# A change to a kernel

A Trainium2 kernel in raw Bass. Each change is traced through the code before it is run; then its result is given, and at the end why.

## The inputs

From the reference program:

~~~python
D_MODEL = 1024
BATCH = 1
SEQ = 1024
DEPTH = 1
DEC_BATCH = 1
DEC_SEQ = 32
PAST_LEN = 1024
CHUNK = 64
SSM_WIDTH = D_MODEL // 2
SSM_GROUP_CH = 16
SSM_GROUPS = SSM_WIDTH // SSM_GROUP_CH
SSM_STATE = 64
POOL_WIDTH = D_MODEL // 2
POOL_WINDOWS = (2, 4, 8, 16)
POOL_GROUPS = len(POOL_WINDOWS)
POOL_GROUP_CH = POOL_WIDTH // POOL_GROUPS
POOL_OUT_CH = D_MODEL // POOL_GROUPS
POOL_HIST = max(POOL_WINDOWS) - 1
IN_WIDTH = SSM_WIDTH + POOL_WIDTH + 2 * D_MODEL
D_FF = -(-8 * D_MODEL // (3 * 256)) * 256
RMS_EPS = 1e-6
A_RE_MAX = -1e-4
kernel_name = "s5_pool_gated_hybrid_stream_step"
~~~

The reference program's inputs, by name, type and shape:

~~~text
x_prompt: float32 [1, 1024, 1024]
x_sample: float32 [1, 32, 1024]
state_ssm_re: float32 [1, 1, 32, 64]
state_ssm_im: float32 [1, 1, 32, 64]
state_pool: float32 [1, 1, 15, 512]
g_mix: float32 [1, 1024]
w_in: float32 [1, 1024, 3072]
ssm_a_re: float32 [1, 32, 64]
ssm_a_im: float32 [1, 32, 64]
ssm_log_dt: float32 [1, 32]
ssm_b_re: float32 [1, 32, 64, 16]
ssm_b_im: float32 [1, 32, 64, 16]
ssm_c_re: float32 [1, 32, 16, 64]
ssm_c_im: float32 [1, 32, 16, 64]
ssm_d: float32 [1, 32, 16]
w_glu_a: float32 [1, 512, 1024]
w_glu_b: float32 [1, 512, 1024]
pool_w: float32 [1, 4, 128, 256]
pool_scale: float32 [1, 1024]
w_out: float32 [1, 1024, 1024]
g_ffn: float32 [1, 1024]
w_ffn_gate: float32 [1, 1024, 2816]
w_ffn_up: float32 [1, 1024, 2816]
w_ffn_down: float32 [1, 2816, 1024]
g_final: float32 [1024]
~~~

## The kernel

This version passes the check below. Parts that the changes do not touch are left out, as marked.

~~~python
from contextlib import ExitStack
import numpy as np
import concourse.bass as bass
from concourse import mybir
from concourse.alu_op_type import AluOpType as ALU
F32 = mybir.dt.float32
F32R = mybir.dt.float32r
I32 = mybir.dt.int32
ACT = mybir.ActivationFunctionType
ds = bass.ds
P = 128
D = 1024
SEQ, DEC = 1024, 32
T = SEQ + DEC
KD = D // P
BLK = T // 3
TT = -(-T // P)
W_SSM = W_POOL = D // 2
# ... lines 19 to 33 left out
SLAB = 8 * P
GELU_C = 2.0 * 0.7978845608028654
GELU_S = 0.044715 ** 0.5
# ... lines 37 to 47 left out
HALF = T // 2
# ... lines 49 to 55 left out
CHUNKS = ((0, 384), (384, 384), (768, 288))
def hybrid_layer(nc, t_in, t_out):
    ctx = ExitStack()
    with ctx:
# ... lines 60 to 64 left out
        def sem(name):
            return ctx.enter_context(nc.semaphore(name))
# ... lines 67 to 69 left out
        gains = sb("gains", [P, 4, KD])
        stage = sb("stage", [P, 2, SLAB])
        w_hi = sb("w_hi", [P, 2, SLAB], F32R)
        w_lo = sb("w_lo", [P, 2, SLAB], F32R)
# ... lines 74 to 85 left out
        x_hi = sb("x_hi", [P, KD, T], F32R, base)
# ... lines 87 to 96 left out
        (xs,) = overlay(("xs", [P, KD, T], F32))
# ... lines 98 to 148 left out
        _, op_hi, pair_y = overlay(("pad30", [P, hg_at], F32), ("op_hi", [P, 28, HALF], F32R), ("pair_y", [P, 2, SLAB], F32))
        _, f2_hi, f2_lo, w2_hi, _, w2_lo = overlay(
            ("pad31", [P, hg_at], F32), ("f2_hi", [P, 2, T], F32R), ("f2_lo", [P, 2, T], F32R),
            ("w2_hi", [P, 2, SLAB], F32R), ("pad32", [P, 2 * T - 2 * SLAB], F32), ("w2_lo", [P, 2, SLAB], F32R))
        (diag2,) = overlay(("diag2", [P, TT, P], F32))
        _, diag3 = overlay(("pad23", [P, 4 * T], F32), ("diag3", [P, 3, P], F32))
        psum = ctx.enter_context(nc.psum_tensor("psum", [P, 8, 512], F32))
        bank_a, bank_b, aux = psum[:, 0:3, :], psum[:, 3:6, :], psum[:, 6:8, :]
        A3, B3 = bank_a[:, :, 0:BLK], bank_b[:, :, 0:BLK]
# ... lines 158 to 161 left out
        def last_bank(i):
            c = CHUNKS[i // KD][1]
            return (bank_a if i % 6 < 3 else bank_b)[:, i % 3, 0:c]
        def chunk(buf, i):
            c0, c = CHUNKS[i // KD]
            return buf[:, i % KD, c0:c0 + c]
# ... lines 168 to 176 left out
            if j in (T3, B22):
                return [(buf_b[:, 4 * (j - T3):4 * (j - T3) + 4, :], 0)]
            return [(buf_a[:, 4 * j:4 * j + 4, :], 0)]
        def op_tile(j, k):
            ap, k0 = [h for h in halves(low_a, low_b, j) if h[1] <= k][-1]
            return op_hi[:, 4 * j + k, :], ap[:, k - k0, :]
        def raw_tile(j, k):
            ap, k0 = [h for h in halves(raw_a, raw_b, j) if h[1] <= k][-1]
            return ap[:, k - k0, :]
        def couple(q):
            return psum[:, 2 * q:2 * q + 2, 0:HB]
        def b2(ap):
            return ap.rearrange("p (b t) -> p b t", b=2)
        sum2 = a8pow[:, :, :, :].rearrange("p a s q -> p (a s q)")
        pair_x = stage
        pairs_at = (pair_x, pair_y)
        w_hi4 = w_hi[:, :, :].rearrange("p s (h c) -> p (s h) c", h=2)
        w_lo4 = w_lo[:, :, :].rearrange("p s (h c) -> p (s h) c", h=2)
        part_s, part_u = part[:, 0, :], part[:, 1, :]
        part_5, part_g = rstd_row[:, 0:HALF], rstd_row[:, HALF:T]
        def raw_piece(st, m, h):
            return pairs_at[st][:, m, h * PIECE:(h + 1) * PIECE]
        def product_raw(st, i):
            return (raw_piece(st, 0, 0), sum1[:, :], sum2, raw_piece(st, 0, 1), raw_piece(st, 0, 0), raw_piece(st, 0, 1),
                    raw_piece(st, 1, 1))[i]
        def quarter(q):
            return {C11: (0, 0), C12: (0, 1), C21: (1, 0), C22: (1, 1)}[q]
        def at_quarter(buf, q):
            m, h = quarter(q)
            return buf[:, m, h * HALF:(h + 1) * HALF]
        def fb(i, par):
            return 36 * i + (14 + 18 * par)
        def pb(i, par):
            return 44 * i + (14 + 22 * par)
        def gate_pair(i, par):
            return 4 * i + (2 + 2 * par)
        FB_END, PB_END = fb(N_LOOP, 0), pb(N_LOOP, 0)
        UP_END = 2 * FCH - 3
        def b3(ap):
            return ap.rearrange("p (b t) -> p b t", b=3)
        consts_in, inv_in, prm_in, gains_in = sem("consts_in"), sem("inv_in"), sem("prm_in"), sem("gains_in")
        bc_in, first_half = sem("bc_in"), sem("first_half")
        second_in = [sem("second_in0"), sem("second_in1")]
        xs_in = [sem(f"xs_in{k}") for k in range(KD)]
        x_in = [sem(f"x_in{i}") for i in range(TT)]
        stage_in = [sem("stage_in0"), sem("stage_in1")]
        hi_ready, lo_ready = sem("hi_ready"), sem("lo_ready")
        tile_done, evac_done = sem("tile_done"), sem("evac_done")
        ones_ready, dve_step = sem("ones_ready"), sem("dve_step")
        x_squared, x_hi_ready, x_lo_ready = sem("x_squared"), sem("x_hi_ready"), sem("x_lo_ready")
        ms_ready, root_ready, diag_ready, row_ready, row_used = (
            sem("ms_ready"), sem("root_ready"), sem("diag_ready"), sem("row_ready"), sem("row_used"))
        u_scaled, pool_out = sem("u_scaled"), sem("pool_out")
        angle_ready, sine_ready = sem("angle_ready"), sem("sine_ready")
        ca_ready, wt_ready, k_turn, k_evac, w_turn, w_evac = (
            sem("ca_ready"), sem("wt_ready"), sem("k_turn"), sem("k_evac"), sem("w_turn"), sem("w_evac"))
        to_zero, k_ready, to_in = sem("to_zero"), sem("k_ready"), sem("to_in")
        ut_out, u_in = sem("ut_out"), sem("u_in")
        pooled_ready, pooled_hi, pooled_lo = sem("pooled_ready"), sem("pooled_hi"), sem("pooled_lo")
        gate_out, gate_in = [sem("gate_out0"), sem("gate_out1")], [sem("gate_in0"), sem("gate_in1")]
        gp_sig, mp_out = sem("gp_sig"), [sem("mp_out0"), sem("mp_out1")]
        s_stacked, ca_stacked = sem("s_stacked"), sem("ca_stacked")
        v_turn, v_evac, s_ready, y_turn, y_evac, st_evac = (
            sem("v_turn"), sem("v_evac"), sem("s_ready"), sem("y_turn"), sem("y_evac"), sem("st_evac"))
        y_out_dram, yt_in = sem("y_out_dram"), [sem(f"yt_in{n}") for n in range(KS)]
        y_sq, y_arg, y_sig, y_val, y_hi_ready, y_lo_ready = (
            sem("y_sq"), sem("y_arg"), sem("y_sig"), sem("y_val"), sem("y_hi_ready"), sem("y_lo_ready"))
        gs_sig, b_sig, mp_in, merged_ready, m_hi_ready, m_lo_ready = (
            sem("gs_sig"), sem("b_sig"), [sem("mp_in0"), sem("mp_in1")], sem("merged_ready"),
            sem("m_hi_ready"), sem("m_lo_ready"))
        ss_turned, hg_hi_ready, hg_lo_ready, sq_ready, sq_used = (
            sem("ss_turned"), sem("hg_hi_ready"), sem("hg_lo_ready"), sem("sq_ready"), sem("sq_used"))
        fs_ready, fh_ready, f_hi_ready, f_lo_ready = (
            sem("fs_ready"), sem("fh_ready"), sem("f_hi_ready"), sem("f_lo_ready"))
        norm_ready, t1_ready, t2_ready, t3_ready, t4_ready = (
            sem("norm_ready"), sem("t1_ready"), sem("t2_ready"), sem("t3_ready"), sem("t4_ready"))
        op_hi_ready, op_lo_ready = sem("op_hi_ready"), sem("op_lo_ready")
        pair_in, sums_ready = [sem("pair_in0"), sem("pair_in1")], sem("sums_ready")
        piece_hi, piece_lo = sem("piece_hi"), sem("piece_lo")
        prod_done, copied, c_taken, down_added = sem("prod_done"), sem("copied"), sem("c_taken"), sem("down_added")
        sig_ready, sig_used, q_ready, q_hi, q_lo = (
            sem("sig_ready"), sem("sig_used"), sem("q_ready"), sem("q_hi"), sem("q_lo"))
        y_scaled, y_stored = sem("y_scaled"), sem("y_stored")
        small_out = sem("small_out")
        xt_in = [sem(f"xt_in{k}") for k in range(KD)]
        w_in = t_in["w_in"][0].rearrange("(k p) n -> p k n", p=P)
        w_a = t_in["w_glu_a"][0].rearrange("(k p) n -> p k n", p=P)
        w_b = t_in["w_glu_b"][0].rearrange("(k p) n -> p k n", p=P)
        w_o = t_in["w_out"][0].rearrange("(k p) n -> p k n", p=P)
        w_g = t_in["w_ffn_gate"][0].rearrange("(k p) n -> p k n", p=P)
        w_u = t_in["w_ffn_up"][0].rearrange("(k p) n -> p k n", p=P)
        w_d = t_in["w_ffn_down"][0].rearrange("(k p) n -> p k n", p=P)
        pool_w = t_in["pool_w"][0]
        xT = t_in["x_turned"]
        u_dram = nc.dram_tensor("u_scratch", [W_SSM, L, NCG], F32).ap()
        y_dram = nc.dram_tensor("y_scratch", [W_SSM, L, NCG], F32).ap()
        gate_dram = nc.dram_tensor("gate_scratch", [D, T], F32).ap()
        mp_dram = nc.dram_tensor("mp_scratch", [D, T], F32).ap()
        x_p, x_s = t_in["x_prompt"][0], t_in["x_sample"][0]
        def tok(tt):
            return min(P, T - tt * P)
        def slab3(slot):
            return stage[:, slot, :].rearrange("p (k n) -> p k n", n=P)
        def spill_mp(sp, g):
            for r in range(2):
                n = 2 * g + r
                sp.wait_ge(evac_done, T_POOL + 5 * g + 4 + r)
                sp.dma_start(mp_dram[n * P:(n + 1) * P, :], gate_t[:, r, :]).then_inc(mp_out[r], 16)
        block = ctx.enter_context(nc.Block())
        @block.sync
        def _(sp):
            def slab(s, slot, pieces):
                if not (isinstance(s, int) and s < 2):
                    sp.wait_ge(lo_ready, s - 1)
                for i, (dst, src) in enumerate(pieces):
                    sp.dma_start(dst, src).then_inc(stage_in[slot], 16)
            def load_xs(k):
                sp.dma_start(xs[:, k, :], xT[k * P:(k + 1) * P, :]).then_inc(xs_in[k], 16)
            def load_x(tt):
                src = x_p[tt * P:(tt + 1) * P, :] if tt < SEQ // P else x_s
                if tt >= XT_SLOTS:
# ... lines 298 to 306 stand in the diff
                sp.dma_start(slab3(s)[:, 4:8], w_in[:, 4:8, s * P:(s + 1) * P]).then_inc(second_in[s], 16)
            for k in range(3, KD):
                load_xs(k)
            sp.dma_start(prm[:], t_in["p_prm"]).then_inc(prm_in, 16)
            sp.dma_start(ident[:], t_in["c_ident"]).then_inc(consts_in, 16)
            for tt in range(XT_SLOTS):
                load_x(tt)
            for s in (2, 3):
                slab(s, s % 2, [(slab3(s % 2), w_in[:, :, s * P:(s + 1) * P])])
            sp.dma_start(b_raw[:], t_in["p_b"]).then_inc(bc_in, 16)
            sp.dma_start(CT[:], t_in["p_c"]).then_inc(bc_in, 16)
            sp.dma_start(inv_count[:], t_in["c_inv_count"]).then_inc(inv_in, 16)
            sp.dma_start(pool_hist[:], t_in["p_hist"]).then_inc(inv_in, 16)
            sp.dma_start(state0[:], t_in["p_state"]).then_inc(inv_in, 16)
            sp.dma_start(d_skip[:], t_in["p_skip"]).then_inc(inv_in, 16)
            for tt in range(XT_SLOTS, TT):
                load_x(tt)
            def gate_slab(n):
                c0 = 2 * W_SSM + n * P
                slab(S_GATE + n, n % 2, [(slab3(n % 2), w_in[:, :, c0:c0 + P])])
            def spill_gate(n):
                sp.wait_ge(gs_sig, n + 1)
                sp.dma_start(gate_dram[n * P:(n + 1) * P, :], gate_at(n)).then_inc(gate_out[n % 2], 16)
            for n in range(4):
                gate_slab(n)
            sp.wait_ge(u_scaled, KS)
            sp.dma_start(u_dram.rearrange("(n p) j c -> p n j c", p=P), UT[:, :, :, :]).then_inc(ut_out, 16)
            spill_gate(0)
            gate_slab(4)
            sp.wait_ge(ut_out, 16)
            for i in range(L):
                sp.dma_start(U[16 * i:16 * i + 16, :, :],
                             u_dram[:, L - 1 - i, :].rearrange("(g h) c -> h g c", h=H)).then_inc(u_in, 16)
            spill_gate(1)
            gate_slab(5)
            spill_gate(2)
            sp.wait_ge(k_ready, 1)
            sp.wait_ge(to_zero, 1)
            for i in range(L):
# ... lines 346 to 358 left out
            def pool_slab(g, i):
                c0 = W_SSM + g * P if i == 0 else 2 * W_SSM + D + (2 * g + i - 1) * P
                slab(S_POOL + 4 * g + i, i % 2, [(slab3(i % 2), w_in[:, :, c0:c0 + P])])
            def pool_w_slab(g):
                slab(S_POOL + 4 * g + 3, 1, [(stage[:, 1, 0:2 * P], pool_w[g])])
            def glu_slab(n):
                half = slab3(n % 2)
                slab(S_GLU + n, n % 2, [(half[:, 0:4], w_a[:, :, n * P:(n + 1) * P]),
                                        (half[:, 4:8], w_b[:, :, n * P:(n + 1) * P])])
# ... lines 368 to 405 left out
            for n in range(KD):
                slab(S_OUT + n, n % 2, [(slab3(n % 2), w_o[:, :, n * P:(n + 1) * P])])
                if n == 1:
                    sp.wait_ge(tile_done, T_OUT)
                    for k in range(KD):
                        sp.dma_start(hT[:, k, :], xT[k * P:(k + 1) * P, :]).then_inc(xt_in[k], 16)
            for f in range(2):
                slab(S_FFN + 2 * f, 0, [(slab3(0), w_g[:, :, f * P:(f + 1) * P])])
                slab(S_FFN + 2 * f + 1, 1, [(slab3(1), w_u[:, :, f * P:(f + 1) * P])])
# ... lines 415 to 422 left out
            down = [stage[:, r, :].rearrange("p (k n) -> p k n", n=4 * P) for r in range(2)]
            for r in range(2):
                slab(S_DOWN + r, r, [(down[r], w_d[:, 0:2, r * 4 * P:(r + 1) * 4 * P])])
            sp.wait_ge(tile_done, T_FFN + 4)
            load_pair(1, w_g, 2)
            sp.wait_ge(lo_ready, S_DOWN + 2)
# ... lines 429 to 444 left out
            sp.wait_ge(piece_lo, FB_END)
            load_pair(0, w_u, 2 * FCH - 2)
            sp.wait_ge(piece_lo, FB_END + 7)
            load_down(1, 2 * FCH - 4)
            sp.wait_ge(piece_lo, FB_END + 14)
            load_down(0, 2 * FCH - 2)
            for i in range(3 * KD):
                n, (c0, c) = i % KD, CHUNKS[i // KD]
                sp.wait_ge(y_scaled, i + 1)
                sp.dma_start(t_out["y"][n * P:(n + 1) * P, c0:c0 + c], chunk(hT, i)).then_inc(y_stored, 16)
            sp.wait_ge(y_stored, 16 * 3 * KD)
            sp.wait_ge(small_out, 16)
        @block.tensor
        def _(pe):
            def tile(t, banks, slot, terms, hi, lo, ready=None, halfway=None):
                if not (isinstance(t, int) and t < 2):
                    pe.wait_ge(evac_done, t - 1)
                for i, (col, k) in enumerate(terms):
                    if halfway is not None and 2 * i == len(terms):
                        halfway()
                    if ready is not None:
                        pe.wait_ge(ready, k + 1)
                    for step, (w, x) in enumerate(((w_hi, hi), (w_hi, lo), (w_lo, hi))):
                        for b in range(3):
                            mm = pe.matmul(banks[:, b, 0:BLK], w[:, slot, col:col + P],
                                           x[:, k, b * BLK:(b + 1) * BLK],
                                           start=(i == 0 and step == 0), stop=(i == len(terms) - 1 and step == 2))
                mm.then_inc(tile_done, 1)
            ALL = [(k * P, k) for k in range(KD)]
            def rstd_rows(n, scaled, tail):
                pe.wait_ge(diag_ready, n)
                for tt in range(TT):
                    out = aux[:, tt // 4, (tt % 4) * P:(tt % 4 + 1) * P] if tt < 8 else tail
                    mm = pe.matmul(out, ones[0:tok(tt), :], scaled[0:tok(tt), tt, 0:tok(tt)], start=True, stop=True)
                mm.then_inc(row_ready, 1)
            def pair_pass(k, n, w, x, first, last):
                banks = bank_b if n else bank_a
                for b in range(3):
# ... lines 483 to 502 stand in the diff
            tile(2, bank_a, 0, ALL, x_hi, x_lo)
            pe.wait_ge(lo_ready, 4)
            tile(3, bank_b, 1, ALL, x_hi, x_lo)
            rstd_rows(1, diag, bank_b[:, 2, 384:384 + DEC])
            def turn_k():
                pe.wait_ge(ca_ready, 1)
                pe.wait_ge(row_used, 1)
                for q in range(4):
                    if q >= 2:
                        pe.wait_ge(k_evac, q - 1)
                    for i in range(4):
                        for comp in range(2):
                            mm = pe.matmul(aux[0:2 * H, q % 2, i * P:(i + 1) * P], BD[:, comp, 4 * q + i, :],
                                           CA[:, comp, 4 * q + i, 0:P], start=(comp == 0), stop=(comp == 1))
                    mm.then_inc(k_turn, 1)
            def turn_w():
                pe.wait_ge(wt_ready, 1)
                pe.wait_ge(k_evac, 4)
                for r in range(8):
                    if r >= 2:
                        pe.wait_ge(w_evac, r - 1)
                    for i in range(4):
                        mm = pe.transpose(aux[:, r % 2, i * P:(i + 1) * P], WT[:, r // 4, 4 * (r % 4) + i, :], ident[:, :])
                    mm.then_inc(w_turn, 1)
            def pool_group(g):
                s0, t0 = 4 * g + S_POOL, 5 * g + T_POOL
                odd, even = (bank_b, bank_a) if g % 2 else (bank_a, bank_b)
                pe.wait_ge(lo_ready, s0 + 1)
                tile(t0, odd, 0, ALL, x_hi, x_lo)
                pe.wait_ge(lo_ready, s0 + 2)
                tile(t0 + 1, even, 1, ALL, x_hi, x_lo)
                pe.wait_ge(lo_ready, s0 + 3)
                tile(t0 + 2, odd, 0, ALL, x_hi, x_lo)
                pe.wait_ge(lo_ready, s0 + 4)
                pe.wait_ge(pooled_lo, g + 1)
                hi, lo = pl_hi[:, :].unsqueeze(1), pl_lo[:, :].unsqueeze(1)
                tile(t0 + 3, even, 1, [(0, 0)], hi, lo)
                tile(t0 + 4, odd, 1, [(P, 0)], hi, lo)
# ... lines 541 to 551 left out
            def turn_y():
# ... lines 553 to 556 left out
                for r in range(12):
# ... lines 558 to 560 left out
                    for i, pr in enumerate(prs):
# ... lines 562 to 565 left out
            for n in range(KD):
                pe.wait_ge(lo_ready, S_GATE + 1 + n)
                if n == 1:
                    pe.wait_ge(row_used, 1)
                tile(T_GATE + n, bank_b if n % 2 else bank_a, n % 2, ALL, x_hi, x_lo)
# ... lines 571 to 581 left out
            with pe.Fori(0, 4) as m:
                for r in range(2):
                    pe.wait_ge(lo_ready, 2 * m + (S_GLU + 1 + r))
                    tile(4 * m + (T_GLU + 2 * r), bank_a, r, [(k * P, k) for k in range(KS)], y_hi, y_lo)
                    tile(4 * m + (T_GLU + 2 * r + 1), bank_b, r, [((KS + k) * P, k) for k in range(KS)], y_hi, y_lo)
# ... lines 587 to 593 left out
            pe.wait_ge(lo_ready, S_OUT + 1)
            tile(T_OUT, bank_a, 0, ALL, x_hi, x_lo, ready=m_lo_ready)
            with pe.Fori(0, 3) as i:
                for r, banks in ((1, bank_b), (0, bank_a)):
                    n = 2 * i + 2 - r
                    pe.wait_ge(lo_ready, n + (S_OUT + 1))
                    tile(n + T_OUT, banks, r, ALL, x_hi, x_lo)
            pe.wait_ge(lo_ready, S_OUT + 8)
            tile(T_OUT + 7, bank_b, 1, ALL, x_hi, x_lo)
            pe.wait_ge(lo_ready, S_FFN + 1)
            tile(T_FFN, bank_a, 0, ALL, hg_hi, hg_lo, ready=hg_lo_ready)
            pe.wait_ge(lo_ready, S_FFN + 2)
            sum_squares(1)
            tile(T_FFN + 1, bank_b, 1, ALL, hg_hi, hg_lo, halfway=lambda: rstd_rows(2, diag2, bank_a[:, 2, 384:384 + DEC]))
            for r, banks in enumerate((bank_a, bank_b)):
                pe.wait_ge(lo_ready, S_FFN + 3 + r)
                tile(T_FFN + 2 + r, banks, r, ALL, hg_hi, hg_lo)
            def down_first(n, r):
                if n % 4 == 0 and r == 0:
                    pe.wait_ge(lo_ready, S_DOWN + 1 + n // 4)
# ... lines 614 to 616 left out
                for step, (w, x) in enumerate(((w_hi, f_hi), (w_hi, f_lo), (w_lo, f_hi))):
                    for b in range(3):
                        mm = pe.matmul((bank_b if n % 2 else bank_a)[:, b, 0:BLK], w[:, n // 4, col:col + P],
                                       x[:, r, b * BLK:(b + 1) * BLK], start=(r == 0 and step == 0),
# ... lines 621 to 623 left out
            def product(j, slot, q, first):
                out = couple(q)
                for k in range(KH):
                    hi, lo = op_tile(j, k)
                    for step, (w, x) in enumerate(((w_hi4, hi), (w_hi4, lo), (w_lo4, hi))):
# ... lines 629 to 633 left out
            def pair(p, f, s0, banks, free, fresh=False):
                qa, qb, qc = banks
                for i, j in enumerate((B11, T1, T2, B21, T3, B22, T4)):
# ... lines 637 to 648 left out
            def down(p, f, s0, d, n):
# ... lines 650 to 657 left out
                for r in range(2):
                    slot = (s0 + 2 * (n // 4) + r) % 4
                    for step, (w, x) in enumerate(((w_hi4, f_hi), (w_hi4, f_lo), (w_lo4, f_hi))):
                        for b in range(3):
                            mm = pe.matmul((bank_b if n % 2 else bank_a)[:, b, 0:BLK], w[:, slot, (n % 4) * P:(n % 4 + 1) * P],
                                           x[:, r, b * BLK:(b + 1) * BLK], start=(r == 0 and step == 0),
# ... lines 664 to 687 left out
            def last_down(i, f):
                (c0, c), n, out = CHUNKS[i // KD], i % KD, last_bank(i)
                hi, lo = (f2_hi, f2_lo) if f else (f_hi, f_lo)
                wh, wl = (w_hi, w_lo) if f else (w2_hi, w2_lo)
                for r in range(2):
                    col = r * 4 * P + (n % 4) * P
                    for step, (w, x) in enumerate(((wh, hi), (wh, lo), (wl, hi))):
                        mm = pe.matmul(out, w[:, n // 4, col:col + P], x[:, r, c0:c0 + c],
                                       start=(f == 0 and r == 0 and step == 0), stop=(f == 1 and r == 1 and step == 2))
                return mm
            def chunk_squares(b):
                c0, c = CHUNKS[b]
                pe.matmul(aux[:, 0, 3 * b:3 * b + 3], ones[:, :], zeros[:, 0:3], start=True, stop=False, skip_group_check=True)
                for n in (5, 6, 7):
# ... lines 702 to 705 left out
                    src = sq_sum[:, c0:c0 + c] if n == 5 else sq_slot(KD * b + n)
# ... lines 707 to 710 left out
                mm.then_inc(ss_turned, 1)
            def chunk_rows(b):
                pe.wait_ge(diag_ready, 3 + b)
                if b:
                    pe.wait_ge(y_scaled, KD * b)
                for j in range(3):
                    t = tok(3 * b + j)
                    mm = pe.matmul(aux[:, 1, j * P:j * P + t], ones[0:t, :], diag3[0:t, j, 0:t], start=True, stop=True)
                mm.then_inc(row_ready, 1)
            pe.wait_ge(q_lo, 4 * (FCH - 2))
            for i in range(6):
                if i in (0, 4):
                    pe.wait_ge(piece_lo, FB_END + 15 + i // 4)
                if i == 0:
                    pe.wait_ge(c_taken, 4 * UP_END + C12)
                if i == 2:
                    pe.wait_ge(c_taken, 4 * UP_END + C21)
                last_down(i, 0)
            pe.wait_ge(q_lo, 4 * (FCH - 1))
            for i in range(3 * KD):
                if i >= 6:
                    pe.wait_ge(evac_done, T_LAST + i - 5)
                    last_down(i, 0)
                if i in (0, 4):
                    pe.wait_ge(piece_lo, FB_END + 17 + i // 4)
                last_down(i, 1).then_inc(tile_done, 1)
                if i >= KD and i % KD == 0:
                    chunk_squares(i // KD - 1)
                if i > KD and i % KD == 2:
                    chunk_rows(i // KD - 1)
            chunk_squares(2)
            chunk_rows(2)
        @block.scalar
        def _(act):
            def split(s, slot, landed, done, cols=SLAB, to=w_hi):
                act.wait_ge(stage_in[slot], landed)
                if done is not None:
                    act.wait_ge(tile_done, done)
# ... lines 749 to 758 stand in the diff
            def square(tt):
                act.wait_ge(x_in[tt], 16)
                row = x_t[0:tok(tt), tt % XT_SLOTS, :]
                act.activation(row, row, ACT.Square, accum_out=ss[0:tok(tt), 0, tt:tt + 1]).then_inc(x_squared, 1)
            def raw_u(n):
                act.wait_ge(tile_done, n + 1)
                banks = bank_b if n % 2 else bank_a
                for b0, nb, c0, nch, to in ((0, 2, 0, 44, 0), (2, 1, 88, 40, 88), (2, 1, 128, 4, NCP + 1)):
                    o = UT[:, n, :, to:to + nb * nch].rearrange("p j (b c) -> p b c j", b=nb)
                    off = 0 if c0 != 128 else 40 * L
# ... lines 769 to 784 stand in the diff
            square(1)
            split(2, 0, landed(2), 1)
            raw_u(0)
            square(2)
            square(3)
            split(3, 1, landed(3), 2)
            raw_u(1)
            act.wait_ge(angle_ready, 1)
            act.activation(pt[:, 8:10, :], pt[:, 6:8, :], ACT.Sin).then_inc(sine_ready, 1)
            for tt in range(4, TT):
                square(tt)
            def root(n):
                act.wait_ge(ms_ready, n)
                act.activation(ss[:, 1, :], ss[:, 0, :], ACT.Sqrt).then_inc(root_ready, 1)
            split(4, 0, landed(4), 3)
            raw_u(2)
            root(1)
            split(5, 1, landed(5), 4)
            act.wait_ge(row_ready, 1)
            raw_u(3)
            def gate(n):
                act.wait_ge(evac_done, T_GATE + n + 1)
                act.activation(gate_at(n), gate_at(n), ACT.Sigmoid).then_inc(gs_sig, 1)
            def split_gate(n):
                split(S_GATE + n, n % 2, landed(S_GATE + n), T_GATE + n - 1)
            split_gate(2)
            gate(0)
            split_gate(3)
            gate(1)
            split_gate(4)
            for q in range(4):
                act.wait_ge(k_turn, q + 1)
                act.activation(K_sb[:, 4 * q:4 * q + 4, :], aux[0:2 * H, q % 2, :].rearrange("h (i c) -> h i c", i=4),
                               ACT.Copy).then_inc(k_evac, 1)
            gate(2)
            split_gate(5)
            def take_w():
                for r in range(8):
                    act.wait_ge(w_turn, r + 1)
                    act.activation(W[:, r // 4, 4 * (r % 4):4 * (r % 4) + 4, :],
                                   aux[:, r % 2, :].rearrange("p (i c) -> p i c", i=4), ACT.Copy).then_inc(w_evac, 1)
# ... lines 826 to 833 left out
            for pr in range(PAIRS):
                act.wait_ge(v_turn, pr + 1)
                act.activation(S[:, :, pr, 1:NCG + 1], aux[:, (pr + 1) % 2, 0:2 * NCG].rearrange("p (a c) -> p a c", a=2),
                               ACT.Copy).then_inc(v_evac, 1)
# ... lines 838 to 842 left out
            def stack_states():
                for comp in range(2):
                    act.wait_ge(s_ready, comp + 1)
                    for g2 in range(2):
                        act.activation(S_st[64 * comp:64 * comp + 64, g2:G:2, :], S[64 * g2:64 * g2 + 64, comp, :, 0:NCG],
                                       ACT.Copy).then_inc(s_stacked, 1)
                act.activation(out_state.rearrange("p s c q -> p c q s"), S[:, :, :, NCP:NCG + 1:NCG - NCP],
                               ACT.Copy).then_inc(st_evac, 1)
            def take_y():
                for r in range(12):
                    g2, n = r % 2, min(3, PAIRS - 3 * (r // 2))
                    act.wait_ge(y_turn, r + 1)
                    act.activation(U[:, 6 * (r // 2) + g2:6 * (r // 2) + 2 * n:2, :],
                                   aux[:, g2, 0:n * NCG].rearrange("p (i c) -> p i c", i=n), ACT.Copy).then_inc(y_evac, 1)
            def gelu(pair):
                for n in pair:
# ... lines 859 to 861 left out
                    act.activation(ge_a[:, n % 2, :], YT[:, n].rearrange("p j c -> p (j c)"), ACT.Square,
                                   scale=GELU_S).then_inc(y_sq, 1)
                for n in pair:
                    act.wait_ge(y_arg, n + 1)
                    act.activation(ge_b[:, n % 2, :], ge_a[:, n % 2, :], ACT.Sigmoid, scale=GELU_C).then_inc(y_sig, 1)
                for n in pair:
                    act.wait_ge(y_val, n + 1)
                    act.activation(y_hi[:, n, :], ge_c[:, n % 2, :], ACT.Copy).then_inc(y_hi_ready, 1)
            def glu(n, r, count):
# ... lines 871 to 874 left out
                act.activation(at_tile(x_hi, n), at_tile(merged, n), ACT.Copy).then_inc(m_hi_ready, 1)
            for g in range(4):
# ... lines 877 to 881 left out
                act.activation(pl_hi[:, :], (sum_b if g % 2 == 0 else sum_a)[:, 0:T], ACT.Copy).then_inc(pooled_hi, 1)
                act.dma_start(t_out["pool"][:, 0, g, :], UP[:, SEQ:SEQ + HIST]).then_inc(pool_out, 16)
                act.dma_start(t_out["pool"][:, 1, g, :], UP[:, T + HIST:T + 2 * HIST]).then_inc(pool_out, 16)
                split(s0 + 3, 1, landed(s0 + 3), t0 + 2, cols=2 * P)
# ... lines 886 to 904 left out
            for n in range(KD):
                split(S_OUT + n + 2, n % 2, landed(S_OUT + n + 2), T_OUT + n + 1)
                act.wait_ge(evac_done, T_OUT + n + 1)
                act.activation(hg_hi[:, n, :], hT[:, n, :], ACT.Copy, scale=gains[:, 1, n:n + 1]).then_inc(hg_hi_ready, 1)
# ... lines 909 to 912 left out
            def hi_f(r, count, to=f_hi):
                act.wait_ge(fh_ready, count)
                act.activation(to[:, r, :], f_h[:, :], ACT.Copy).then_inc(f_hi_ready, 1)
# ... lines 916 to 924 left out
            def op_high(j):
# ... lines 926 to 929 left out
                for raw, k in halves(raw_a, raw_b, j):
                    ins = act.activation(op_hi[:, 4 * j + k:4 * j + k + raw.shape[1], :], raw, ACT.Copy)
                ins.then_inc(op_hi_ready, 1)
            def high(st, i, slot, done, sums=None, arrived=None):
# ... lines 934 to 938 left out
                act.activation(w_hi4[:, slot % 4, :], product_raw(st, i), ACT.Copy).then_inc(piece_hi, 1)
# ... lines 940 to 942 left out
            def down_high(st, j, slot, done, arrived=None):
# ... lines 944 to 946 left out
                act.activation(w_hi4[:, slot % 4, :], raw_piece(st, j // 2, j % 2), ACT.Copy).then_inc(piece_hi, 1)
            def keep(to, q, done):
                act.wait_ge(prod_done, done)
                act.activation(b2(to), couple(q), ACT.Copy).then_inc(copied, 1)
# ... lines 951 to 954 left out
            def hi_q(q, c, p, to=f_hi):
# ... lines 956 to 959 left out
                act.activation(at_quarter(to, q), at_quarter(gs, q), ACT.Copy).then_inc(q_hi, 1)
# ... lines 961 to 1043 left out
            def last_high(j):
                st, r, to = (1, j, w2_hi) if j < 2 else (0, j - 2, w_hi)
                act.wait_ge(pair_in[st], last_in + 32)
                act.wait_ge(prod_done, PB_END + (11, 12, 12, 14)[j])
                act.activation(to[:, r, :], pairs_at[st][:, r, :], ACT.Copy).then_inc(piece_hi, 1)
            up_phase(p + 1, 0, 1, b + 7, (2, 1, 0), c, last_high, f2_hi)
            def chunk_root(b):
                act.wait_ge(ms_ready, 3 + b)
                cols = slice(3 * b, 3 * b + 3)
                act.activation(ss[:, 1, cols], ss[:, 0, cols], ACT.Sqrt).then_inc(root_ready, 1)
            for i in range(3 * KD):
                n, (c0, c) = i % KD, CHUNKS[i // KD]
# ... lines 1056 to 1062 left out
                act.activation(sq_slot(i) if n else sq_sum[:, c0:c0 + c], chunk(hT, i), ACT.Square).then_inc(sq_ready, 1)
# ... lines 1064 to 1067 left out
        def _(pool):
            def lo(s, slot, cols=SLAB, hi=w_hi, to=w_lo):
                pool.wait_ge(hi_ready, s + 1)
                pool.tensor_tensor(to[:, slot, 0:cols], stage[:, slot, 0:cols], hi[:, slot, 0:cols],
                                   ALU.subtract).then_inc(lo_ready, 1)
# ... lines 1073 to 1077 left out
            for s in range(8, S_GLU):
                lo(s, s % 2, 2 * P if s >= S_POOL and s % 4 == 3 else SLAB)
# ... lines 1080 to 1122 left out
                    low(st, i, s0 + i, f + i + 1)
                pool.wait_ge(piece_lo, f + 7)
            def down_low(st, s0, f):
                for j in range(4):
                    pool.wait_ge(piece_hi, f + j + 1)
                    pool.tensor_tensor(w_lo4[:, (s0 + j) % 4, :], raw_piece(st, j // 2, j % 2), w_hi4[:, (s0 + j) % 4, :],
                                       ALU.subtract).then_inc(piece_lo, 1)
            pair_low(1, 0, 0, 0, 32)
            pair_low(0, 3, 7, 1, 32)
            with pool.Fori(0, N_LOOP) as i:
                for par in range(2):
                    p, s0, f, st = gate_pair(i, par), (14 + 18 * par) % 4, fb(i, par), 1 - par
                    pair_low(st, s0, f, p, 96 * i + (32 * 2 if par == 0 else 32 * 3))
                    down_low(1 - st, s0 + 7, f + 7)
                    pair_low(st, s0 + 11, f + 11, p + 1, 96 * i + (32 * 3 if par == 0 else 32 * 4))
            p, last_in = UP_END - 1, 32 * (3 * N_LOOP + 2)
            pair_low(1, 2, FB_END, p, last_in)
            pair_low(0, 1, FB_END + 7, p + 1, last_in)
            for j in range(4):
                st, r, hi, to = (1, j, w2_hi, w2_lo) if j < 2 else (0, j - 2, w_hi, w_lo)
                pool.wait_ge(piece_hi, FB_END + 15 + j)
                pool.tensor_tensor(to[:, r, :], pairs_at[st][:, r, :], hi[:, r, :], ALU.subtract).then_inc(piece_lo, 1)
            for b, (c0, c) in enumerate(CHUNKS):
                for n in range(1, 6):
                    pool.wait_ge(sq_ready, KD * (b + 1) + n + 1)
                    pool.wait_ge(sq_used, sq_adds(b) + n - 1)
                    pool.tensor_tensor(sq_sum[:, c0:c0 + c], sq_sum[:, c0:c0 + c], sq_slot(KD * b + n),
                                       ALU.add).then_inc(sq_used, 1)
        @block.vector
        def _(dve):
            steps = [0]
            def then(ins):
                steps[0] += 1
                ins.then_inc(dve_step, 1)
                dve.wait_ge(dve_step, steps[0])
            def tt_(out, a, b, op):
                return dve.tensor_tensor(out, a, b, op)
            MUL, ADD, SUB = ALU.mult, ALU.add, ALU.subtract
            dve.memset(zeros[:, :], 0.0)
# ... lines 1162 to 1170 stand in the diff
                w = c.stop - c.start
                dve.tensor_scalar(ss[:, 0, c], mean_in, 1.0 / D, EPS, MUL, ADD).then_inc(ms_ready, 1)
                dve.wait_ge(root_ready, n)
                then(dve.reciprocal(ss[:, 2, c], ss[:, 1, c]))
                then(tt_(ss[:, 3, c], ss[:, 2, c], ss[:, 2, c], MUL))
                then(tt_(ss[:, 3, c], ss[:, 3, c], ss[:, 0, c], MUL))
                then(dve.tensor_scalar(ss[:, 3, c], ss[:, 3, c], -0.5, 1.5, MUL, ADD))
                then(tt_(ss[:, 2, c], ss[:, 2, c], ss[:, 3, c], MUL))
                tt_(scaled[:, :, :], ident[:, :].unsqueeze(1).to_broadcast([P, w, P]),
                    ss[:, 2, c].unsqueeze(2).to_broadcast([P, w, P]), MUL).then_inc(diag_ready, 1)
            def take_rows(n, tail):
                dve.wait_ge(row_ready, n)
                dve.tensor_copy(rstd_row[:, 0:SEQ], aux[:, :, :].rearrange("p b c -> p (b c)"))
                if n == 1:
                    dve.wait_ge(evac_done, 4)
                dve.tensor_copy(rstd_row[:, SEQ:T], tail[:, 2, 384:384 + DEC]).then_inc(row_used, 1)
                dve.wait_ge(row_used, n)
            dve.wait_ge(prm_in, 16)
            q = [pt[:, i, :] for i in range(30)]
            def exp_of(out, x, k, r, p):
                then(dve.tensor_scalar(x, x, -87.0, 88.0, ALU.max, ALU.min))
                then(dve.tensor_scalar(k, x, 1.4426950408889634, None, MUL))
                then(dve.tensor_scalar(k, k, MAGIC, None, ADD))
                then(dve.tensor_scalar(k, k, MAGIC, None, SUB))
                then(dve.scalar_tensor_tensor(r, k, -LN2[0], x, MUL, ADD))
                then(dve.scalar_tensor_tensor(r, k, -LN2[1], r, MUL, ADD))
                then(dve.tensor_scalar(p, r, EXP_POLY[0], None, MUL))
                for coef in EXP_POLY[1:]:
                    then(dve.scalar_tensor_tensor(p, p, coef, r, ADD, MUL))
                then(dve.tensor_scalar(r.bitcast(I32), k, 127.0, 8388608.0, ADD, MUL))
                then(dve.scalar_tensor_tensor(out, p, 1.0, r, ADD, MUL))
            def cmul(re, im, ar, ai, br, bi, t1, t2):
                tt_(t1, ar, br, MUL)
                then(tt_(t2, ai, bi, MUL))
                then(tt_(re, t1, t2, SUB))
                tt_(t1, ar, bi, MUL)
                then(tt_(t2, ai, br, MUL))
                then(tt_(im, t1, t2, ADD))
# ... lines 1209 to 1251 left out
            dve.wait_ge(bc_in, 32)
            t1, t2 = [tmp_a[:, i * PAIRS * H:(i + 1) * PAIRS * H].rearrange("p (q h) -> p q h", h=H) for i in range(2)]
            cmul(BB[:, 0], BB[:, 1], bc_h(q[13]), bc_h(q[14]), b_raw[:, 0], b_raw[:, 1], t1, t2)
            for comp in range(2):
                for g2 in range(2):
                    half = slice(64 * g2, 64 * g2 + 64)
                    dve.tensor_copy(BD[half, comp, :, 16 * g2:16 * g2 + 16], BB[half, comp])
# ... lines 1259 to 1269 left out
            def scale_all_u():
                take_rows(1, bank_b)
# ... lines 1272 to 1285 left out
            def take_pool(g):
                t0 = 5 * g + T_POOL
                banks = bank_b if t0 % 2 else bank_a
# ... lines 1289 to 1297 left out
                tt_(UP[:, HIST:HIST + 2 * BLK].rearrange("p (b t) -> p b t", b=2), banks[:, 0:2, 0:BLK],
                    rstd_row[:, 0:2 * BLK].rearrange("p (b t) -> p b t", b=2), MUL)
                tt_(UP[:, HIST + 2 * BLK:HIST + SEQ], banks[:, 2, 0:BLK - DEC], rstd_row[:, 2 * BLK:SEQ], MUL)
                tt_(UP[:, 2 * HIST + SEQ:], banks[:, 2, BLK - DEC:BLK], rstd_row[:, SEQ:], MUL).then_inc(evac_done, 1)
# ... lines 1302 to 1449 left out
            def pool_last(g, r):
# ... lines 1451 to 1453 left out
                dve.scalar_tensor_tensor(b3(gate_t[:, r, :]), bank3(t), gains[:, 3, 2 * g + r:2 * g + r + 1],
# ... lines 1455 to 1470 left out
            def merge(n, m, r):
# ... lines 1472 to 1483 left out
                tt_(at_tile(x_lo, n), at_tile(merged, n), at_tile(x_hi, n), SUB).then_inc(m_lo_ready, 1)
# ... lines 1485 to 1489 left out
            for n in range(KD):
# ... lines 1491 to 1494 left out
                dve.scalar_tensor_tensor(hg_lo[:, n, :], hT[:, n, :], gains[:, 1, n:n + 1], hg_hi[:, n, :], MUL,
# ... lines 1496 to 1498 left out
            take_rows(2, bank_a)
# ... lines 1500 to 1514 left out
            def norm(k):
                for h in range(2):
                    j = ((B11, T3), (B21, B22))[k // KH][h]
                    cols = slice(h * HALF, (h + 1) * HALF)
                    ins = dve.scalar_tensor_tensor(raw_tile(j, k % KH), hT[:, k, cols], gains[:, 1, k:k + 1], rstd_row[:, cols],
# ... lines 1520 to 1581 left out
            def chunk_rstd(b):
                dve.wait_ge(ss_turned, 2 + b)
                inverse_root(3 + b, aux[:, 0, 3 * b:3 * b + 3], diag3, slice(3 * b, 3 * b + 3))
            def scale_last(i):
# ... lines 1586 to 1589 left out
                dve.scalar_tensor_tensor(chunk(hT, i), chunk(hT, i), gains[:, 2, i % KD:i % KD + 1], aux[:, 1, 0:c], MUL,
# ... lines 1591 to 1648 left out
INPUTS = ["x_prompt", "x_sample", "state_ssm_re", "state_ssm_im", "state_pool", "g_mix", "w_in", "ssm_a_re", "ssm_a_im",
# ... lines 1650 to 1652 left out
def kernel(**inputs):
# ... lines 1654 to 1676 left out
    t_in = {n: nc.dram_tensor(f"in_{n}", a.shape, F32, kind="ExternalInput").ap() for n, a in arrays.items()}
# ... lines 1678 to 1684 left out
~~~

## The check

Each version is built for the chip and then run in the instruction-level simulator with its race detector on. The run must end, and the outputs must be finite and agree with the reference within bounds. A version can fail by a data race, a semaphore race, a deadlock, NaN or inf, wrong values, a read of memory that it has not written, or a refusal by the build. The simulator fills memory that was never written with NaN and refuses most reads of bytes that still belong to an earlier tile.

## Change 1, to the kernel above

~~~diff
--- before.py
+++ after.py
@@ -298,9 +298,8 @@
                     sp.wait_ge(x_squared, tt - XT_SLOTS + 1)
                 sp.dma_start(x_t[0:tok(tt), tt % XT_SLOTS, :], src).then_inc(x_in[tt], 16)
             sp.dma_start(gains[:], t_in["p_gains"]).then_inc(gains_in, 16)
-            load_xs(0)
-            slab(0, 0, [(slab3(0)[:, 0:4], w_in[:, 0:4, 0:P])])
-            slab(1, 1, [(slab3(1)[:, 0:4], w_in[:, 0:4, P:2 * P])])
+            for c0, c1 in ((0, BLK), (BLK, T)):
+                sp.dma_start(xs[:, 0, c0:c1], xT[0:P, c0:c1]).then_inc(xs_in[0], 16)
             load_xs(1)
             load_xs(2)
             for s in range(2):
@@ -483,20 +482,30 @@
                     mm = pe.matmul(banks[:, b, 0:BLK], w[:, n, k * P:(k + 1) * P], x[:, k, b * BLK:(b + 1) * BLK],
                                    start=first, stop=last)
                 return mm
+            for b in range(3):
+                if b < 2:
+                    pe.wait_ge(x_hi_ready, b + 1)
+                for n in range(2):
+                    if b == 0:
+                        pe.wait_ge(first_half, n + 1)
+                    pe.matmul((bank_b if n else bank_a)[:, b, 0:BLK], w_hi[:, n, 0:P], x_hi[:, 0, b * BLK:(b + 1) * BLK],
+                              start=True, stop=False)
             for k in range(KD):
-                pe.wait_ge(x_hi_ready, k + 1)
-                for n in range(2):
-                    if k == 0:
-                        pe.wait_ge(first_half, n + 1)
-                    if k == KD // 2:
-                        pe.wait_ge(hi_ready, n + 1)
-                    pair_pass(k, n, w_hi, x_hi, k == 0, False)
+                if k:
+                    pe.wait_ge(x_hi_ready, k + 2)
+                    for n in range(2):
+                        if k == KD // 2:
+                            pe.wait_ge(hi_ready, n + 1)
+                        pair_pass(k, n, w_hi, x_hi, False, False)
                 pe.wait_ge(x_lo_ready, k + 1)
                 for n in range(2):
                     pair_pass(k, n, w_hi, x_lo, False, False)
+                if k >= KD // 2:
+                    for n in range(2):
+                        pe.wait_ge(lo_ready, n + 1)
+                        pair_pass(k - KD // 2, n, w_lo, x_hi, False, False)
             for n in range(2):
-                pe.wait_ge(lo_ready, n + 1)
-                for k in range(KD):
+                for k in range(KD // 2, KD):
                     mm = pair_pass(k, n, w_lo, x_hi, False, k == KD - 1)
                 mm.then_inc(tile_done, 1)
             pe.wait_ge(lo_ready, 3)
@@ -749,10 +758,10 @@
                 act.activation(to[:, slot, 0:cols], stage[:, slot, 0:cols], ACT.Copy).then_inc(hi_ready, 1)
             def landed(s):
                 return 16 * (s // 2 + 1) + (64 if s >= S_OUT else 16 * ((s - S_GLU) // 2 + 1) if s >= S_GLU else 0)
-            def half(s, h):
-                act.wait_ge((second_in if h else stage_in)[s], 16)
-                cols = slice(h * SLAB // 2, (h + 1) * SLAB // 2)
-                act.activation(w_hi[:, s, cols], stage[:, s, cols], ACT.Copy).then_inc(hi_ready if h else first_half, 1)
+            def second_half(s):
+                act.wait_ge(second_in[s], 16)
+                act.wait_ge(first_half, s + 1)
+                act.activation(w_hi[:, s, SLAB // 2:], stage[:, s, SLAB // 2:], ACT.Copy).then_inc(hi_ready, 1)
             def take_hi(k):
                 act.wait_ge(xs_in[k], 16)
                 act.activation(x_hi[:, k, :], xs[:, k, :], ACT.Copy, scale=gains[:, 0, k:k + 1]).then_inc(x_hi_ready, 1)
@@ -769,16 +778,18 @@
                     i0 = banks[:, b0:b0 + nb, off:off + nch * L].rearrange("p b (c j) -> p b c j", j=L)
                     ins = act.activation(o, i0, ACT.Copy)
                 ins.then_inc(evac_done, 1)
+            for s in range(2):
+                act.dma_start(slab3(s)[:, 0:4], w_in[:, 0:4, s * P:(s + 1) * P]).then_inc(stage_in[s], 16)
             act.wait_ge(ones_ready, 1)
             act.activation(head[:, :], zeros[:, :], ACT.Copy)
             act.wait_ge(gains_in, 16)
-            take_hi(0)
-            half(0, 0)
-            half(1, 0)
+            for i, (c0, c1) in enumerate(((0, BLK), (BLK, T))):
+                act.wait_ge(xs_in[0], 16 * (i + 1))
+                act.activation(x_hi[:, 0, c0:c1], xs[:, 0, c0:c1], ACT.Copy, scale=gains[:, 0, 0:1]).then_inc(x_hi_ready, 1)
             take_hi(1)
             take_hi(2)
-            half(0, 1)
-            half(1, 1)
+            second_half(0)
+            second_half(1)
             for k in range(3, KD):
                 take_hi(k)
             square(0)
@@ -1162,9 +1173,12 @@
             dve.memset(ss[:, :, :], 1.0)
             dve.memset(ones[:, :], 1.0).then_inc(ones_ready, 1)
             dve.wait_ge(gains_in, 16)
+            for s in range(2):
+                dve.wait_ge(stage_in[s], 16)
+                dve.tensor_copy(w_hi[:, s, 0:SLAB // 2], stage[:, s, 0:SLAB // 2]).then_inc(first_half, 1)
             for k in range(KD):
-                dve.wait_ge(xs_in[k], 16)
-                dve.wait_ge(x_hi_ready, k + 1)
+                dve.wait_ge(xs_in[k], 16 if k else 32)
+                dve.wait_ge(x_hi_ready, k + 2)
                 dve.scalar_tensor_tensor(x_lo[:, k, :], xs[:, k, :], gains[:, 0, k:k + 1], x_hi[:, k, :], MUL,
                                          SUB).then_inc(x_lo_ready, 1)
             def inverse_root(n, mean_in, scaled, c=slice(0, TT)):
~~~

### Trace

1. The diff, hunk by hunk.
- SP: `load_xs(0)` becomes two DMAs into `xs[:, 0, 0:BLK]` and `xs[:, 0, BLK:T]`, both adding 16 to `xs_in[0]`. The first-half slab loads of slabs 0 and 1 leave this queue.
- PE: the k = 0 `w_hi`·`x_hi` pass is unrolled by bank b. The x_hi waits move to k + 2, and `w_lo` passes for k = 0..3 move into the loop. Banks 0..5 of `psum`, and `x_hi_ready`, `first_half`, `hi_ready`, `lo_ready`, `x_lo_ready`.
- ACT helpers: `half` becomes `second_half`, which waits on `second_in[s]` and `first_half`.
- ACT body: two DMAs fill `slab3(s)[:, 0:4]` and add to `stage_in[s]`. `take_hi(0)` is split at column BLK = 1056/3 = 352, with waits on `xs_in[0]` at 16 and 32.
- DVE: two copies `stage` to `w_hi`, first halves, adding to `first_half`. The `x_lo` waits become 32 for k = 0 and k + 2 for `x_hi_ready`.

2. Count of `x_hi_ready`. ACT adds 1 after columns 0:352 of x_hi 0, 1 after columns 352:1056, then 1 each for k = 1..7, for a total of 9. PE waits 1 for b = 0 (columns 0:352), 2 for b = 1 (352:704), and b = 2 (704:1056) is covered by the same 2. For k = 1 PE waits 3, and for k = 7 it waits 9. DVE waits 2 for k = 0 and 9 for k = 7. All the printed waits match the producers.

3. Does each PSUM group still open once and close once? For bank b the first matmul is the b-loop one with `start=True`, once for `bank_a` and once for `bank_b`. All six banks are opened before the k loop reaches the x_lo pass. Each group sits in its own bank, so no start clears another group's bits. The `w_lo` products: k = 4..7 in the main loop gives `k - KD // 2` = 0..3, and the tail gives 4..7. Every product is present once, with `stop` at k = 7. `tile_done` is still incremented twice, n = 0 then n = 1. The sum is complete.

4. Is `w_lo` ready when it is read early? At k = 4 PE waits `lo_ready` 1 before n = 0 and 2 before n = 1. The pool's `lo` waits `hi_ready` s + 1 and subtracts the whole slab. `hi_ready` s + 1 comes from `second_half(s)`, which itself waited `first_half` s + 1, so both halves of `w_hi` are written before the subtract. This closes for s = 0 and s = 1.

5. Is the first half of `w_hi` right? DVE runs `dve.wait_ge(stage_in[s], 16)`, then `tensor_copy(w_hi[:, s, 0:SLAB // 2], stage[...])`. The DMA covers `slab3(s)[:, 0:4]`, which is columns 0:512 of 1024. The halves agree: `SLAB // 2` = 512. Source F32 and destination F32R are both in SBUF, and DVE already writes other split operands such as `x_lo` and `hg_lo`. PE at b = 0 waits `first_half` 1 then 2 and reads column block 0 only.

6. Is `stage_in[s]` mixed with later increments? SP's next use is slab 2 on slot 0, behind `sp.wait_ge(lo_ready, 1)`. That follows the pool's read, ACT's second-half copy, `first_half` and DVE's wait at 16. For slot 1, slab 3 waits `lo_ready` 2 in the same way. So the ACT-queue increment to 16 is finished and consumed before SP adds the next one. The two queues never have increments to one `stage_in` in flight together. `second_in` holds one DMA each.

7. Can this start-up cycle? ACT issues its DMAs before any wait, and its second-half copies wait on `first_half`. DVE produces `first_half` after `gains_in` and `stage_in`, with no dependence on ACT's later work. DVE's x_lo 0 then waits `x_hi_ready` 2, which ACT reaches from `xs_in[0]` alone. The pool follows `hi_ready`, and PE follows all of them. No cycle is visible.

8. Now `xs_in[0]`. SP runs
`for c0, c1 in ((0, BLK), (BLK, T)): sp.dma_start(xs[:, 0, c0:c1], xT[0:P, c0:c1]).then_inc(xs_in[0], 16)`
with no wait between the two. Both are in flight together on one semaphore, whose final value is 32. ACT's first trip is `act.wait_ge(xs_in[0], 16)` and then it reads `xs[:, 0, 0:352]`. Does 16 prove that piece 0 has landed?

9. Each piece spans 128 partitions, so each is spread over 16 DMA engines and each engine posts +1. The Trainium skill's DMA page, in its section on why a DMA increments its semaphore by 16, says that with two DMAs in flight on one semaphore a wait for the first 16 can pass before the first has fully landed, because the second's early engine completions fill the count. For example, 15 engines done with piece 0 and one of those also done with piece 1 give 15 + 1 = 16. The sixteenth engine's partitions of columns 0:352 are then still unwritten. ACT would read them and x_hi 0 would be wrong there.

10. Might both DMAs sharing the SP queue order it? The same page says that completion is not FIFO per issuing engine. Within one SDMA engine the increments keep order, but across 16 engines nothing does. No other wait closes it either: `gains_in` covers only `gains`, and ACT's own DMAs touch `stage`. ACT's read at 16 has no other ordering with piece 0.

11. The other waits on this semaphore: ACT's second trip at 32 and DVE's `32` for k = 0 both take the full total, so they are sound. The printed passing code keeps one semaphore per `load_xs(k)` and a separate `second_in` for the half slabs, and `bc_in` with two DMAs is waited at 32. The partial wait at 16 is new here.

12. Weighing. The PE regrouping, the DVE copy, the moved slab DMAs and the shifted counts all close. One fault stands: the wait at 16 on `xs_in[0]`, which increments of either of two unordered DMAs can meet. It is present at the very start on every schedule, whatever the simulated timing makes of the data. The race is on the semaphore, so a detector should name it as a semaphore race before any stale read shows as a data race or as NaN. The forecast is a failure by semaphore race on `xs_in[0]`.

Verdict before the run: it fails with a semaphore race (chance of passing: 7 in 100).

### Result

The version failed with a semaphore race.

~~~text
SemaphoreRace: Activation (I-5876) waits for semaphore $108 xs_in0 >= 16, which can be met by SP (I-53) (incremented it to 16) and also by SP (I-54) (incremented it to 32): on hardware the wait may pass after either.
~~~

## Trying a fix

Steps 8 and 9 of the trace found this fault. The message's `SP (I-53)` and `SP (I-54)` are the two piece loads, taking `xs_in0` to 16 and 32; Activation's `>= 16` is the first trip's wait. Each piece needs its own semaphore; no load has to be delayed.

~~~diff
--- before.py
+++ after.py
@@ -219,4 +219,5 @@
         second_in = [sem("second_in0"), sem("second_in1")]
         xs_in = [sem(f"xs_in{k}") for k in range(KD)]
+        xs_rest = sem("xs_rest")
         x_in = [sem(f"x_in{i}") for i in range(TT)]
         stage_in = [sem("stage_in0"), sem("stage_in1")]
@@ -299,6 +300,6 @@
                 sp.dma_start(x_t[0:tok(tt), tt % XT_SLOTS, :], src).then_inc(x_in[tt], 16)
             sp.dma_start(gains[:], t_in["p_gains"]).then_inc(gains_in, 16)
-            for c0, c1 in ((0, BLK), (BLK, T)):
-                sp.dma_start(xs[:, 0, c0:c1], xT[0:P, c0:c1]).then_inc(xs_in[0], 16)
+            for arrived, c0, c1 in ((xs_in[0], 0, BLK), (xs_rest, BLK, T)):
+                sp.dma_start(xs[:, 0, c0:c1], xT[0:P, c0:c1]).then_inc(arrived, 16)
             load_xs(1)
             load_xs(2)
@@ -784,6 +785,6 @@
             act.activation(head[:, :], zeros[:, :], ACT.Copy)
             act.wait_ge(gains_in, 16)
-            for i, (c0, c1) in enumerate(((0, BLK), (BLK, T))):
-                act.wait_ge(xs_in[0], 16 * (i + 1))
+            for arrived, c0, c1 in ((xs_in[0], 0, BLK), (xs_rest, BLK, T)):
+                act.wait_ge(arrived, 16)
                 act.activation(x_hi[:, 0, c0:c1], xs[:, 0, c0:c1], ACT.Copy, scale=gains[:, 0, 0:1]).then_inc(x_hi_ready, 1)
             take_hi(1)
@@ -1178,5 +1179,7 @@
                 dve.tensor_copy(w_hi[:, s, 0:SLAB // 2], stage[:, s, 0:SLAB // 2]).then_inc(first_half, 1)
             for k in range(KD):
-                dve.wait_ge(xs_in[k], 16 if k else 32)
+                dve.wait_ge(xs_in[k], 16)
+                if k == 0:
+                    dve.wait_ge(xs_rest, 16)
                 dve.wait_ge(x_hi_ready, k + 2)
                 dve.scalar_tensor_tensor(x_lo[:, k, :], xs[:, k, :], gains[:, 0, k:k + 1], x_hi[:, k, :], MUL,
~~~

Each piece now has one DMA on its own semaphore, so 16 is the full count and only that DMA can supply it. DVE waits for both before reading all of `xs[:, 0, :]`. The printed declarations, counted on from `$108` for `xs_in0`, reach about `$231`, so one more semaphore should fit in 256. The shifted `x_hi_ready` counts and the slab hand-over recount correctly. The remaining risk is a second fault, likely only in left-out lines. Chance of passing: 90 in 100.

The patched version passed the check.

The pass confirms separate semaphores as a cure in the simulator; the patched version was not run on a chip. The split and both early starts remain. DVE's wait on `xs_rest` repeats order that `x_hi_ready` 2 already gives. "Each piece needs its own semaphore" holds only while both loads stay in flight together and the first trip starts on the first piece: a first trip that waits for 32, or a second load that SP issues only after its own wait for 16 on `xs_in[0]`, would remove the race too.

## Why change 1 failed

A wait for a partial count of DMA increments is safe only if each increment that it does not count is ordered after the wait or after the increments that it does count. Here neither held. The Trainium skill's DMA page gives the reason: engines finish independently, and one queue gives no FIFO completion. Before the change, `load_xs(0)` was the one printed DMA on its semaphore, so 16 was its full count. By that page a chip could read stale partitions of the first piece into `x_hi` (not run).

The trace in hindsight. The forecast was right. Steps 8 to 10 decided it, and they hold. Step 4 rests on the `lo` calls for slabs 0 and 1, which are left out. Step 7 is wrong that ACT reaches `x_hi_ready` 2 from `xs_in[0]` alone: ACT first waits for `ones_ready` and `gains_in`. Neither closes a cycle, since DVE adds to `ones_ready` before the waits in question and SP issues the `gains` load before the two pieces. The patched version keeps the regrouped matmuls, the DVE copies, the moved slab loads and the shifted counts, so its pass bears them out together in the simulator, though no run tested one of them alone.

To carry over. When one load is split into several DMAs so that a consumer can start on the first piece, check that no wait takes a partial count of a semaphore that several unordered DMAs increment; issue from one queue does not order their completion.
